# Modulated transformer block with windowed attention and expert-choice feed-forward layer

A Trainium2 kernel in raw Bass, and a series of changes to it. Each change is traced through the code, then its result is given.

The kernel runs one transformer block over 128 context and 512 latent tokens: modulation, attention over 80 head-and-tile units, routing, and 16 experts. SP streams weights in 4096-column units through six ring slots and two more in `reg2_qt`, PE does the matmuls and transposes into eight PSUM banks, and ACT does the exponentials, squares, Silu and copies out of PSUM. DVE does maxima, modulation, the `top_eight` rounds and the weighing of expert outputs, while Pool gathers each expert's rows by indirect DMA and scatters the results with an accumulating DMA. Order between engines and DMAs comes only from counting semaphores that the code raises and waits for by hand. Buffers such as `reg1`, `reg2_qt` and `kt` are reused by successive phases, so those waits also guard reuse.

## The inputs

The reference program's inputs, by name, type and shape:

~~~text
x_prompt: float32 [1, 128, 1024]
x_sample: float32 [1, 512, 1024]
cache_a_k: float32 [1, 1, 128, 2, 64]
cache_a_v: float32 [1, 1, 128, 2, 64]
cache_b_k: float32 [1, 1, 128, 2, 64]
cache_b_v: float32 [1, 1, 128, 2, 64]
c: float32 [1, 1024]
c_ctx: float32 [1024]
w_ada: float32 [1, 1024, 6144]
b_ada: float32 [1, 6144]
g_pre_attn: float32 [1, 1024]
w_in: float32 [1, 1024, 1536]
g_qa: float32 [1, 64]
g_ka: float32 [1, 64]
sink_b: float32 [1, 8]
w_out: float32 [1, 1024, 1024]
g_post_attn: float32 [1, 1024]
g_pre_ffn: float32 [1, 1024]
w_router: float32 [1, 1024, 16]
w_gate: float32 [1, 16, 1024, 1024]
w_up: float32 [1, 16, 1024, 1024]
w_down: float32 [1, 16, 1024, 1024]
g_post_ffn: float32 [1, 1024]
~~~

## The kernel

This version passes the check below. Parts that the changes do not touch are left out, as marked.

~~~python
from contextlib import ExitStack
import numpy as np
import concourse.bass as bass
from concourse import mybir
F32 = mybir.dt.float32
I32 = mybir.dt.int32
U32 = mybir.dt.uint32
ALU = mybir.AluOpType
ACT = mybir.ActivationFunctionType
AX = mybir.AxisListType
P = 128
D = 1024
KC = D // P
CTX = 128
LAT = 512
TILES = (CTX + LAT) // P
LT = LAT // P
TOK = CTX + LAT
DH = 64
HEADS = 8
PAIRS = HEADS // 2
E = 16
CAP_L = 2 * LAT // E
CAP_C = 2 * CTX // E
CPAD = 32
HALF = D // 2
QUART = D // 4
N_MOD = 6
EPS = 1e-6
SLOTS = 6
UNIT = 4096
NEG = -1e30
CTX_ROWS = 4 * CTX + 4 * (CPAD - CAP_C)
UNITS = ([("ada", m, h) for m in (0, 1) for h in (0, 1)] + [("win", s, 0) for s in range(3)]
         + [("ada", m, h) for m in (2, 3, 4, 5) for h in (0, 1)] + [("wout", 0, h) for h in (0, 1)])
UNIT_SLOT = [1, 2, 3, 4, 5, 0, 1, 2, 3, 4, 2, 3, 4, 2, 3, 4, 5]
ADA_AFTER = {2: 2, 5: 3, 8: 4, 11: 5}
MODS = (0, 1, 2, 3, 4, 5)
COLS = {0: 0, 1: 1, 3: 2, 4: 3}
OUT_ORDER = [1, 2, 3, 4, 0]
HEAD_UNITS = ([(0, h, t) for t in range(TILES) for h in range(HEADS)]
              + [(1, h, t) for t in OUT_ORDER for h in range(HEADS)])
A_UNITS = TILES * HEADS
OUT_STEPS = {2: (0, 3), 3: (3, 6), 4: (6, 9), 5: (9, 12), 6: (12, 14), 7: (14, 16)}
def slot_of(u):
    return UNIT_SLOT[u]
def unit_before(u, s):
    return max((v for v in range(u) if slot_of(v) == s), default=None)
def key_parts(g, t):
    if t == 0:
        return [(0, TOK, CTX)]
    if g == 0:
        return [(0, 0, 512), (512, 512, TOK - 512)]
    lo, hi = max(0, t - 2), min(LT - 1, t)
    return [(0, 0, CTX), (CTX, CTX + lo * P, (hi + 1 - lo) * P)]
def key_count(g, t):
    return sum(n for _, _, n in key_parts(g, t))
def value_blocks(g, t):
    if t == 0:
        return [4]
    if g == 0:
        return [-1, 0, 1, 2, 3]
    return [-1] + list(range(max(0, t - 2), min(LT - 1, t) + 1))
def build(nc, A, out):
    ctx = ExitStack()
    with ctx:
        def sb(name, n, dt=F32):
            return ctx.enter_context(nc.sbuf_tensor(name, [P, n], dt))
        def sem(name):
            return ctx.enter_context(nc.semaphore(name))
        def dram(name, shape):
            return nc.dram_tensor(name, shape, F32, kind="Internal").ap()
# ... lines 73 to 94 left out
        def ring_slot(s):
            if s >= SLOTS:
                return reg2_qt[:, (s - SLOTS) * UNIT:(s - SLOTS + 1) * UNIT]
            return ring[:, s * UNIT:(s + 1) * UNIT]
# ... lines 99 to 119 left out
        gate_rows = qt[:, 3072:3072 + 2 * D].rearrange("p (c n) -> p c n", c=2)
        cmod = colmod[:, :].rearrange("p (m c k) -> p m c k", m=4, c=2)
        modq = mod[:, :].rearrange("p (m n) -> p m n", m=N_MOD)
        ss1, ms1, rs1 = small[:, 0:5], small[:, 5:10], small[:, 10:15]
        sso, mso, rso = small[:, 15:20], small[:, 20:25], small[:, 25:30]
        ss2, ms2, rs2 = small[:, 30:35], small[:, 35:40], small[:, 40:45]
        ssh, msh, rsh = small[:, 45:53], small[:, 53:61], small[:, 61:69]
        mx, negm, den, rden, esink = (small[:, 69 + 2 * i:71 + 2 * i] for i in range(5))
        lmax, lsum, lrec = small[:, 80:85], small[:, 85:90], small[:, 90:95]
        ssf, msf, rsf = small[:, 95:100], small[:, 100:105], small[:, 105:110]
        logit = kt[:, 0:80].rearrange("p (t e) -> p t e", t=TILES)
        expl = kt[:, 80:160].rearrange("p (t e) -> p t e", t=TILES)
        aff = kt[0:E, 256:256 + TOK]
        vals_l, vals_c = kt[0:E, 1024:1024 + CAP_L], kt[0:E, 1088:1088 + CAP_C]
        idxu_l = kt[0:E, 1104:1104 + CAP_L].bitcast(U32)
        idxu_c = kt[0:E, 1168:1168 + CAP_C].bitcast(U32)
        idxf_l, idxf_c = kt[0:E, 1184:1184 + CAP_L], kt[0:E, 1248:1248 + CAP_C]
        lists = kt[0:E, 1280:1280 + 4 * P].rearrange("e (a r) -> e a r", a=4)
        row_l = kt[:, 1800:1800 + E + 1].bitcast(I32)
        row_c = kt[:, 1820:1820 + E + 1].bitcast(I32)
        g_l, g_c = kt[:, 1840:1840 + E], kt[:, 1856:1856 + E]
        get_l, get_c = kt[:, 1872:1873].bitcast(I32), kt[:, 1873:1874].bitcast(I32)
        put_l, put_c = kt[:, 1874:1875].bitcast(I32), kt[:, 1875:1876].bitcast(I32)
        xg_l, xg_c = reg1[:, 0:512], reg1[:, 512:768]
        xT_l = [v.rearrange("p (j h s) -> p j h s", j=4, h=2) for v in (reg1[:, 768:1280], kt[:, 2048:2560])]
        xT_c = [v.rearrange("p (j q s) -> p j q s", j=2, q=4) for v in (reg1[:, 1280:1536], kt[:, 2560:2816])]
        s_l, s_c = reg1[:, 1536:2048], reg1[:, 2048:2304]
        a_l, a_c = reg1[:, 2304:2816], reg1[:, 2816:3072]
        aT_l = reg1[:, 3072:3584].rearrange("p (j h s) -> p j h s", j=4, h=2)
        aT_c = reg1[:, 3584:3840].rearrange("p (j q s) -> p j q s", j=2, q=4)
        y_l, y_c = reg1[:, 3840:4352], reg1[:, 4352:4608]
        squares = x_in
        zeros = qt[:, 0:QUART]
        rows_l, rows_c = dram("rows_l", [2 * LAT, HALF]), dram("rows_c", [CTX_ROWS, QUART])
        sum_l, sum_c = dram("sum_l", [2 * LAT, HALF]), dram("sum_c", [CTX_ROWS, QUART])
        ps = ctx.enter_context(nc.psum_tensor("ps", [P, 8, 512], F32))
# ... lines 156 to 158 left out
        def scores_at(u):
            return two[u % 2] if u < A_UNITS else ps[:, u % 2, :]
# ... lines 161 to 203 left out
        N_EARLY = 6
        N_CONSTS = 17
        LOADS = [sum((2 if UNITS[v][:2] == ("win", 0) else 1) for v in range(len(UNITS)) if slot_of(v) == s)
# ... lines 207 to 209 left out
        def _(sp):
            sp.dma_start(cvec[:, :], A["c_columns"]).then_inc(cond_in, 16)
            freed = []
            n_half = n_ada = 0
# ... lines 214 to 224 left out
            for u, (kind, m, h) in enumerate(UNITS):
                dst = ring_slot(slot_of(u))
                before = unit_before(u, slot_of(u))
                if before is not None:
                    sp.wait_ge(*freed[before])
                if u == 2:
                    for t in range(TILES):
                        src = A["x_prompt"][0] if t == 0 else A["x_sample"][0, (t - 1) * P:t * P]
                        sp.dma_start(x_in[:, t, :], src).then_inc(x_loaded[t], 16)
                if kind == "ada":
                    src = A["w_ada"][0].rearrange("(p c) n -> p c n", c=KC)[:, 4 * h:4 * h + 4, m * D:(m + 1) * D]
                    sp.dma_start(dst.rearrange("p (c n) -> p c n", c=4), src).then_inc(slot_in[slot_of(u)], 16)
                elif kind == "win":
                    w = A["w_in"][0].rearrange("(c p) n -> p c n", p=P)
                    d = dst.rearrange("p (c n) -> p c n", c=KC)
                    if m == 0:
                        sp.dma_start(d[:, :, 0:256], w[:, :, 512:768]).then_inc(slot_in[slot_of(u)], 16)
                        sp.dma_start(d[:, :, 256:512], w[:, :, 1280:1536]).then_inc(slot_in[slot_of(u)], 16)
                    else:
                        first = 0 if m == 1 else 768
                        sp.dma_start(d, w[:, :, first:first + 512]).then_inc(slot_in[slot_of(u)], 16)
                else:
                    src = A["w_out"][0].rearrange("(c p) n -> p c n", p=P)[:, 4 * h:4 * h + 4, :]
                    sp.dma_start(dst.rearrange("p (c n) -> p c n", c=4), src).then_inc(slot_in[slot_of(u)], 16)
            sp.wait_ge(qkT_ready, 3 * TILES + 1)
            sp.wait_ge(ada_done, N_MOD)
            sp.dma_start(masks, A["window_masks"].rearrange("a p j -> p a j")).then_inc(masks_in, 16)
            for t in range(TILES):
                src = A["x_prompt"][0] if t == 0 else A["x_sample"][0, (t - 1) * P:t * P]
                sp.dma_start(xr[:, t, :], src).then_inc(x_again, 16)
            def expert_weight(e, kind, half, s):
                w = (A["w_gate"], A["w_up"], A["w_down"])[kind]
                src = w[0].rearrange("e (c p) n -> e p c n", p=P)[e][:, 4 * half:4 * half + 4, :]
                sp.dma_start(ring_slot(s).rearrange("p (c n) -> p c n", c=4), src).then_inc(slot_in[s], 16)
            for s in (1, 2, 3, 0, 4, 5):
                sp.wait_ge(*freed[unit_before(len(UNITS), s)])
                if s == 0:
                    sp.wait_ge(pv_done, len(HEAD_UNITS) // 2)
                expert_weight(0, s // 2, s % 2, s)
            sp.wait_ge(scores_done, len(HEAD_UNITS))
            sp.wait_ge(rows_stored, 16 * TILES)
            sp.wait_ge(xn_turned, 2 * TILES)
            for half in (0, 1):
                expert_weight(1, 0, half, SLOTS + half)
            def expert_loads(e, odd, last=False):
                for half, used in ((0, up_a), (1, up_b)):
                    sp.wait_ge(used, e)
                    expert_weight(e, 1, half, 2 + half)
                if not last:
                    for half, used in ((0, gate_a), (1, gate_b)):
                        sp.wait_ge(used, e)
                        expert_weight(e + 1, 0, half, half if odd else SLOTS + half)
                for half, used in ((0, down_a), (1, down_b)):
                    sp.wait_ge(used, e)
                    expert_weight(e, 2, half, 4 + half)
            with sp.Fori(0, E // 2 - 1) as pair:
                expert_loads(pair * 2 + 1, True)
                expert_loads(pair * 2 + 2, False)
            expert_loads(E - 1, True, last=True)
            sp.wait_ge(added_l, 16 * (E + 1))
            sp.wait_ge(added_c, 16 * (E + 1))
            for t in range(TILES):
                src = (sum_c[0:4 * CTX].rearrange("(p q) n -> p (q n)", q=4) if t == 0 else
                       sum_l[2 * (t - 1) * P:2 * t * P].rearrange("(p q) n -> p (q n)", q=2))
                sp.dma_start(total[:, t, :], src).then_inc(sum_in[t], 16)
        @block.tensor
        def _(pe):
            def landed(u):
                loads = sum((2 if UNITS[v][:2] == ("win", 0) else 1) for v in range(u + 1) if slot_of(v) == slot_of(u))
                pe.wait_ge(slot_in[slot_of(u)], 16 * loads)
            def unit_at(u, c):
                return ring_slot(slot_of(u)).rearrange("p (c n) -> p c n", c=c)
            ada_units = [u for u, x in enumerate(UNITS) if x[0] == "ada"]
            win_units = [u for u, x in enumerate(UNITS) if x[0] == "win"]
# ... lines 299 to 312 left out
            def mod_columns(n, m):
                pe.wait_ge(mod_ready, m + 1)
                if n:
                    pe.wait_ge(modcol_ready, n)
                for j in range(2):
                    last = pe.transpose(ps[:, 7, j * P:(j + 1) * P], modq[:, m, j * P:(j + 1) * P], ident[:, :])
                last.then_inc(modcol_done, 1)
# ... lines 320 to 323 left out
            def turn_x(c):
                if c >= 2:
                    pe.wait_ge(ht_ready, c - 1)
                    pe.wait_ge(htc_ready, c - 1)
                for t in range(TILES):
                    if c == 0:
                        pe.wait_ge(x_normed, t + 1)
                    o = ps[:, 5 + c % 2, 0:P] if t == 0 else ps[:, 2 + c % 2, (t - 1) * P:t * P]
                    last = pe.transpose(o, x_in[:, t, c * P:(c + 1) * P], ident[:, :])
                last.then_inc(xt_done, 1)
# ... lines 334 to 386 left out
            def scores(u):
                g, h, t = HEAD_UNITS[u]
                if u == 0:
                    pe.wait_ge(qkT_ready, 3 * TILES + 1)
                if u >= 2:
                    pe.wait_ge(exp_done, u - 1)
                for at, k0, n in key_parts(g, t):
                    last = pe.matmul(scores_at(u)[:, at:at + n], qT[:, 1 - g, h % 4, t * P:(t + 1) * P],
                                     kT[:, g, h // 4, k0:k0 + n], start=True, stop=True)
                last.then_inc(scores_done, 1)
            def turn_probs(u):
                g, h, t = HEAD_UNITS[u]
                pe.wait_ge(probs_ready, u + 1)
                if u == 0:
                    pe.wait_ge(mod_ready, N_MOD)
                if u:
                    pe.wait_ge(pT_ready, u)
                for b in range(key_count(g, t) // P):
                    last = pe.transpose(two[2][:, b * P:(b + 1) * P], probs[:, u % 2, b * P:(b + 1) * P], ident[:, :])
                last.then_inc(probs_turned, 1)
# ... lines 407 to 426 left out
            def cast_gate(n, r):
                cond, half = divmod(r, 2)
                k = 4 * n + r
                if n == 0:
                    bank = 2 + r % 2
                    if r == 0:
                        pe.wait_ge(gate_gained, 1)
                        pe.wait_ge(exp_done, A_UNITS)
                else:
                    bank = 4 + r % 2
                    if r == 0:
                        pe.wait_ge(gate_gained, 2)
                        pe.wait_ge(h2_ready, 2 * TILES)
                if r >= 2:
                    pe.wait_ge(gate_ready, k - 1)
                for q in (0, 1):
                    row = 32 * (2 * half + q) + cond
                    last = pe.matmul(ps[:, bank, q * QUART:(q + 1) * QUART],
                                     ident[:, row:row + 1].to_broadcast([P, P]), modq[:, (2, 5)[n], :],
                                     start=True, stop=True)
                last.then_inc(gate_cast, 1)
# ... lines 448 to 467 left out
            def turn_x1(o, half):
                t, n = OUT_ORDER[o], 2 * o + half
                after = o >= TILES - 2
                pe.wait_ge(xn_ready, o + 1)
                if 0 < n < 2 * TILES - 3:
                    pe.wait_ge(h2_ready, n)
                elif n == 2 * TILES - 3:
                    pe.wait_ge(pT_ready, n_units)
                elif n:
                    pe.wait_ge(h2_ready, n - 1)
                bank = 4 if after and half else 5
                for c in range(4):
                    last = pe.transpose(ps[:, bank, c * P:(c + 1) * P],
                                        xn[:, t, (4 * half + c) * P:(4 * half + c + 1) * P], ident[:, :])
                last.then_inc(xn_turned, 1)
            def route_logits(o):
                t = OUT_ORDER[o]
                pe.wait_ge(h2_ready, 2 * o + 2)
                if o == 0:
                    pe.wait_ge(attn_ready, n_units // 2)
                for c in range(KC):
                    last = pe.matmul(ps[:, 6 if t else 7, t * E:(t + 1) * E], h2T[:, c, t * P:(t + 1) * P],
                                     wr[:, c * E:(c + 1) * E], start=(c == 0), stop=(c == KC - 1))
                last.then_inc(router_done, 1)
            scores(0)
            scores(1)
# ... lines 494 to 507 left out
            project_out(4, 0, KC)
            for o in range(3):
                route_logits(o)
            turn_x1(3, 0)
            project_out(4, KC, KC + 4)
            turn_x1(3, 1)
            project_out(4, KC + 4, 2 * KC)
            route_logits(3)
            pe.wait_ge(aff_ready, 1)
            for t in range(1, TILES):
                last = pe.transpose(ps[0:E, 2, (t - 1) * P:t * P], expl[:, t, :], ident[:, :])
            last.then_inc(aff_turned, 1)
            turn_x1(4, 0)
            turn_x1(4, 1)
            route_logits(4)
            for r in range(4):
                cast_gate(1, r)
            pe.wait_ge(aff_ready, 2)
            pe.transpose(ps[0:E, 3, 0:P], expl[:, 0, :], ident[:, :]).then_inc(aff_turned, 1)
            pe.wait_ge(lists_ready, 1)
            for a in range(4):
                last = pe.transpose(ps[:, 7, a * E:(a + 1) * E], lists[:, a, :], ident[0:E, 0:E])
            last.then_inc(lists_turned, 1)
            G, U, GC, Y, YC, TX, TC, TA = (ps[:, b, :] for b in range(8))
            def turn_rows(n):
                pe.wait_ge(gathered_l, n * 16 + 16)
                pe.wait_ge(gathered_c, n * 16 + 16)
                for j in range(4):
                    pe.transpose(TX[:, j * P:(j + 1) * P], xg_l[:, j * P:(j + 1) * P], ident[:, :])
                for j in range(2):
                    last = pe.transpose(TC[:, j * P:(j + 1) * P], xg_c[:, j * P:(j + 1) * P], ident[:, :])
                last.then_inc(xe_turned, 1)
            def weight_in(s, e):
                pe.wait_ge(slot_in[s], e * 16 + 16 * (LOADS[s] + 1))
            def gate_in(half, pair, odd):
                if odd:
                    pe.wait_ge(slot_in[SLOTS + half], pair * 16 + 16)
                else:
                    pe.wait_ge(slot_in[half], pair * 16 + 16 * (LOADS[half] + 1))
            def product_l(s, o, x):
                w = ring_slot(s).rearrange("p (c n) -> p c n", c=4)
                hf = s % 2
                for j in range(4):
                    for n in (0, 1):
                        last = pe.matmul(o[64 * n:64 * n + 64, :], x[:, j, hf, :], w[:, j, n * HALF:(n + 1) * HALF],
                                         start=(hf == 0 and j == 0), stop=(hf == 1 and j == 3))
                return last
            def product_c(s, o, x):
                w = ring_slot(s).rearrange("p (c n) -> p c n", c=4)
                hf = s % 2
                for j in range(4):
                    c = 4 * hf + j
                    for q in range(4):
                        last = pe.matmul(o[32 * q:32 * q + 32, :], x[:, c % 2, c // 2, :],
                                         w[:, j, q * QUART:(q + 1) * QUART], start=(c == 0), stop=(c == KC - 1))
                return last
            pe.wait_ge(rows_ready, 1)
            pe.wait_ge(gate_ready, 8)
            turn_rows(0)
            def gate_product(pair, odd, half):
                gate_in(half, pair, odd)
                s = SLOTS * odd + half
                product_c(s, GC[:, 0:QUART], xT_c[odd])
                product_l(s, G, xT_l[odd]).then_inc((gate_a, gate_b)[half], 1)
            def expert(e, odd, following):
                weight_in(2, e)
                pe.wait_ge(silu_done, e * 2 + 2)
                product_c(2, GC[:, QUART:], xT_c[odd])
                product_l(2, U, xT_l[odd]).then_inc(up_a, 1)
                turn_rows(e + 1)
                weight_in(3, e)
                product_c(3, GC[:, QUART:], xT_c[odd]).then_inc(up_c, 1)
                product_l(3, U, xT_l[odd]).then_inc(up_b, 1)
                pe.wait_ge(act_c_ready, e + 1)
                if following:
                    pe.wait_ge(xe_ready, e + 2)
                    gate_product(*following, 0)
                for j in range(2):
                    last = pe.transpose(TC[:, QUART + j * P:QUART + (j + 1) * P], a_c[:, j * P:(j + 1) * P],
                                        ident[:, :])
                last.then_inc(act_c_turned, 1)
                pe.wait_ge(act_l_ready, e + 1)
                for j in range(4):
                    last = pe.transpose(TA[:, j * P:(j + 1) * P], a_l[:, j * P:(j + 1) * P], ident[:, :])
                last.then_inc(act_l_turned, 1)
                if following:
                    gate_product(*following, 1)
                pe.wait_ge(y_ready, e + 1)
                weight_in(4, e)
                pe.wait_ge(actT_c_ready, e + 1)
                product_c(4, YC[:, 0:QUART], aT_c)
                pe.wait_ge(actT_l_ready, e + 1)
                product_l(4, Y, aT_l).then_inc(down_a, 1)
                weight_in(5, e)
                product_c(5, YC[:, 0:QUART], aT_c)
                product_l(5, Y, aT_l).then_inc(down_b, 1)
            pe.wait_ge(xe_ready, 1)
            gate_product(0, 0, 0)
# ... lines 606 to 612 left out
        def _(act):
            n_loads = [0]
            def load(dst, src, **how):
                act.dma_start(dst, src, **how).then_inc(consts_in, 16)
                n_loads[0] += 1
            act.dma_start(ident[:, :], A["identity"]).then_inc(early_in, 16)
            act.dma_start(gpre[:, :], A["g_pre_columns"]).then_inc(early_in, 16)
            b_rows = A["b_ada"][0].rearrange("(m q n) -> q m n", m=N_MOD, q=4)
# ... lines 621 to 639 left out
            act.wait_ge(silu_cleared, 1)
            act.activation(silu[:, :, 0:2], cvec[:, :].rearrange("p (c k) -> p k c", c=2), ACT.Silu).then_inc(silu_ready, 1)
            for t in range(TILES):
                act.wait_ge(x_loaded[t], 16)
                act.activation(xn[:, t, :], x_in[:, t, :], ACT.Square, accum_out=ss1[:, t:t + 1]).then_inc(x_squared, 1)
            for t in range(TILES):
                act.wait_ge(x_rstd, t + 1)
                act.activation(x_in[:, t, :], x_in[:, t, :], ACT.Identity, scale=rs1[:, t:t + 1]).then_inc(x_normed, 1)
            act.wait_ge(modcol_ready, 2)
            for c in range(KC):
                act.wait_ge(xt_done, c + 1)
                act.activation(hT[:, c, 0:P], ps[:, 5 + c % 2, 0:P], ACT.Identity, bias=cmod[:, 0, 0, c:c + 1],
                               scale=cmod[:, 1, 0, c:c + 1]).then_inc(htc_ready, 1)
            for i in range(3 * TILES):
                s, t = divmod(i, TILES)
# ... lines 655 to 671 left out
            def exponentials(u):
                g, h, t = HEAD_UNITS[u]
                n = key_count(g, t)
                b = u % 2
                act.wait_ge(negmax_ready, u + 1)
                if u >= 2:
                    act.wait_ge(probs_turned, u - 1)
                if g:
                    act.activation(esink[:, b:b + 1], sink[:, h:h + 1], ACT.Exp, bias=negm[:, b:b + 1]).then_inc(sink_exp, 1)
                act.activation(probs[:, b, 0:n], scores_at(u)[:, 0:n], ACT.Exp, bias=negm[:, b:b + 1],
                               scale=DH ** -0.5, accum_out=den[:, b:b + 1]).then_inc(exp_done, 1)
            def copy_gate(n, r):
                cond, half = divmod(r, 2)
                act.wait_ge(gate_cast, 4 * n + r + 1)
                bank = (4 + r % 2) if n else (2 + r % 2)
                act.activation(gate_rows[:, cond, half * HALF:(half + 1) * HALF], ps[:, bank, :],
                               ACT.Copy).then_inc(gate_ready, 1)
            def square_out(o):
                t = OUT_ORDER[o]
                act.wait_ge(wout_done, o + 1)
                act.activation(xn[:, t, :].rearrange("p (a n) -> p a n", a=2), out_lat if t else out_ctx, ACT.Square,
                               accum_out=sso[:, t:t + 1]).then_inc(o_squared, 1)
            def square_x1(o):
                t = OUT_ORDER[o]
                act.wait_ge(x1_ready, o + 1)
                act.activation(xn[:, t, :], xr[:, t, :], ACT.Square, accum_out=ss2[:, t:t + 1]).then_inc(x1_squared, 1)
            def normalise_x1(o):
                t = OUT_ORDER[o]
                act.wait_ge(x1_rstd, o + 1)
                act.activation(xn[:, t, :], xr[:, t, :], ACT.Identity, scale=rs2[:, t:t + 1]).then_inc(xn_ready, 1)
            def store_rows(o):
                t = OUT_ORDER[o]
                act.wait_ge(xn_ready, o + 1)
                if t == 0:
                    act.dma_start(rows_c[0:4 * CTX].rearrange("(p q) n -> p (q n)", q=4), xn[:, 0, :]).then_inc(rows_stored, 16)
                else:
                    act.dma_start(rows_l[2 * (t - 1) * P:2 * t * P].rearrange("(p q) n -> p (q n)", q=2),
                                  xn[:, t, :]).then_inc(rows_stored, 16)
            exponentials(0)
            for u in range(n_units):
# ... lines 712 to 718 left out
                k = u // 2
                if k >= 2:
                    act.wait_ge(pv_done, k - 1)
                n = key_count(g, t)
                act.activation(pT[:, k % 2, u % 2, 0:n], two[2][:, 0:n], ACT.Copy).then_inc(pT_ready, 1)
                if o == 0 and j < 4:
                    copy_gate(0, j)
            for step in (square_out, square_x1, normalise_x1, store_rows):
                step(3)
            square_out(4)
            act.wait_ge(logits_ready, 1)
            act.activation(expl[:, 1:, :], logit[:, 1:, :], ACT.Exp).then_inc(logits_exp, 1)
            square_x1(4)
            normalise_x1(4)
            store_rows(4)
            act.wait_ge(logits_ready, 2)
            act.activation(expl[:, 0, :], logit[:, 0, :], ACT.Exp).then_inc(logits_exp, 1)
            for r in range(4):
                copy_gate(1, r)
            def silu_gate(e):
                act.wait_ge(gate_b, e + 1)
                act.activation(s_c, ps[:, 2, 0:QUART], ACT.Silu).then_inc(silu_done, 1)
                act.activation(s_l, ps[:, 0, :], ACT.Silu).then_inc(silu_done, 1)
            def copy_turned(e):
                act.wait_ge(act_c_turned, e + 1)
                act.activation(aT_c.rearrange("p j q s -> p (j q s)"), ps[:, 6, QUART:], ACT.Copy).then_inc(actT_c_ready, 1)
                act.wait_ge(act_l_turned, e + 1)
                act.activation(aT_l.rearrange("p j h s -> p (j h s)"), ps[:, 7, :], ACT.Copy).then_inc(actT_l_ready, 1)
            silu_gate(0)
            with act.Fori(0, E - 1) as e:
                copy_turned(e)
                silu_gate(e + 1)
            copy_turned(E - 1)
            for t in range(TILES):
                act.wait_ge(sum_in[t], 16)
                act.activation(squares[:, t, :], total[:, t, :], ACT.Square,
                               accum_out=ssf[:, t:t + 1]).then_inc(f_squared, 1)
            for t in range(TILES):
# ... lines 757 to 761 left out
        def _(dve):
            chain = [0]
            def link(ins):
                ins.then_inc(dve_step, 1)
                chain[0] += 1
                dve.wait_ge(dve_step, chain[0])
# ... lines 768 to 774 left out
            def columns(m):
                n = COLS[m]
                dve.wait_ge(modcol_done, n + 1)
                for cond in (0, 1):
                    dst = cmod[:, n, cond, :].rearrange("p (q j) -> p q j", j=2)
                    if n % 2 == 0:
                        last = dve.tensor_copy(dst, cols[:, :, :, cond])
                    else:
                        g = gpre[:, (n // 2) * KC:(n // 2 + 1) * KC].rearrange("p (q j) -> p q j", j=2)
                        last = dve.scalar_tensor_tensor(dst, cols[:, :, :, cond], 1.0, g, ALU.add, ALU.mult)
                last.then_inc(modcol_ready, 1)
# ... lines 786 to 821 left out
            def paired(x3):
                return x3.rearrange("p (s j) d -> p j s d", s=2)
            def same(x3):
                return x3
# ... lines 826 to 921 left out
            def attn_out(k):
                g, h, t = HEAD_UNITS[2 * k]
                dve.wait_ge(pv_done, k + 1)
                dve.tensor_copy(attnT[:, 4 * g + h // 2, t * P:(t + 1) * P],
                                ps[:, 6 + k % 2, 0:P]).then_inc(attn_ready, 1)
            def out_mean(o):
                t = OUT_ORDER[o]
                dve.wait_ge(o_squared, o + 1)
                dve.tensor_scalar(mso[:, t:t + 1], sso[:, t:t + 1], 1.0 / D, EPS, ALU.mult, ALU.add).then_inc(o_mean, 1)
            def gate_out(o):
                t = OUT_ORDER[o]
                dve.wait_ge(o_rstd, o + 1)
                if o == 0:
                    dve.wait_ge(gate_ready, 4)
                dve.scalar_tensor_tensor(xn[:, t, :].rearrange("p (a n) -> p a n", a=2), out_lat if t else out_ctx,
                                         rso[:, t:t + 1],
                                         gate_rows[:, min(t, 1), :].rearrange("p (a n) -> p a n", a=2),
                                         ALU.mult, ALU.mult).then_inc(o_scaled, 1)
            def add_out(o):
                t = OUT_ORDER[o]
                if o == 0:
                    dve.wait_ge(x_again, 16 * TILES)
                dve.wait_ge(o_scaled, o + 1)
                dve.tensor_tensor(xr[:, t, :], xr[:, t, :], xn[:, t, :], ALU.add).then_inc(x1_ready, 1)
            def x1_mean_of(o):
                t = OUT_ORDER[o]
                dve.wait_ge(x1_squared, o + 1)
                dve.tensor_scalar(ms2[:, t:t + 1], ss2[:, t:t + 1], 1.0 / D, EPS, ALU.mult, ALU.add).then_inc(x1_mean, 1)
            def modulate_x1(o, half):
                t = OUT_ORDER[o]
                cond, tt = min(t, 1), slice(t * P, (t + 1) * P)
                dve.wait_ge(xn_turned, 2 * o + half + 1)
                bank = 4 if o >= TILES - 2 and half else 5
                v = ps[:, bank, :].rearrange("p (c n) -> p c n", c=4)
                scale, shift = (cmod[:, m, cond, 4 * half:4 * half + 4].unsqueeze(2).to_broadcast([P, 4, P]) for m in (3, 2))
                link(dve.tensor_tensor(v, v, scale, ALU.mult))
                dve.tensor_tensor(h2T[:, 4 * half:4 * half + 4, tt], v, shift, ALU.add).then_inc(h2_ready, 1)
            maxima(0)
            for u in range(n_units):
# ... lines 961 to 992 left out
            modulate_x1(3, 1)
            def softmax(n, tiles, bank):
                k = tiles.stop - tiles.start
                lg = ps[:, bank, tiles.start * E:tiles.stop * E].rearrange("p (t e) -> p t e", t=k)
                wide = lambda v: v[:, tiles].unsqueeze(2).to_broadcast([P, k, E])
                link(dve.tensor_reduce(lmax[:, tiles], lg, AX.X, ALU.max))
                dve.tensor_tensor(logit[:, tiles, :], lg, wide(lmax), ALU.subtract).then_inc(logits_ready, 1)
                dve.wait_ge(logits_exp, n)
                link(dve.tensor_reduce(lsum[:, tiles], expl[:, tiles, :], AX.X, ALU.add))
                link(dve.reciprocal(lrec[:, tiles], lsum[:, tiles]))
                dve.tensor_tensor(expl[:, tiles, :], expl[:, tiles, :], wide(lrec), ALU.mult).then_inc(aff_ready, 1)
            def top_eight(vals, idx, part, r, cap):
                k = slice(8 * r, 8 * r + 8)
                link(dve.max(vals[:, k], part))
                link(dve.max_index(idx[:, k], vals[:, k], part))
                if 8 * r + 8 < cap:
                    link(dve.match_replace(part, vals[:, k], part, -1.0))
            dve.wait_ge(router_done, TILES - 1)
            softmax(1, slice(1, TILES), 6)
            dve.wait_ge(aff_turned, 1)
            link(dve.tensor_copy(aff[:, CTX:], ps[0:E, 2, :]))
            among = {0: lambda: out_mean(4), 1: lambda: gate_out(4), 2: lambda: add_out(4), 3: lambda: x1_mean_of(4),
                     5: lambda: (modulate_x1(4, 0), modulate_x1(4, 1))}
            for r in range(CAP_L // 8):
                top_eight(vals_l, idxu_l, aff[:, CTX:], r, CAP_L)
                if r in among:
                    among[r]()
            dve.wait_ge(router_done, TILES)
            softmax(2, slice(0, 1), 7)
            dve.wait_ge(aff_turned, 2)
            link(dve.tensor_copy(aff[:, 0:CTX], ps[0:E, 3, 0:CTX]))
            for r in range(CAP_C // 8):
                top_eight(vals_c, idxu_c, aff[:, 0:CTX], r, CAP_C)
            link(dve.tensor_copy(idxf_l, idxu_l))
            link(dve.tensor_copy(idxf_c, idxu_c))
            dve.wait_ge(pad_set, 3)
            for h in (0, 1):
                o = h * CAP_L
                dve.tensor_scalar(lists[:, 0, o:o + CAP_L], idxf_l, 2.0, float(h), ALU.mult, ALU.add)
                dve.tensor_copy(lists[:, 1, o:o + CAP_L], vals_l)
            for q in range(4):
                o = q * CPAD
                dve.tensor_scalar(lists[:, 2, o:o + CAP_C], idxf_c, 4.0, float(q), ALU.mult, ALU.add)
                last = dve.tensor_copy(lists[:, 3, o:o + CAP_C], vals_c)
            last.then_inc(lists_ready, 1)
            dve.wait_ge(lists_turned, 1)
            turned = ps[:, 7, 0:4 * E].rearrange("p (a e) -> p a e", a=4)
            dve.tensor_copy(row_l[:, 0:E], turned[:, 0, :])
            dve.tensor_copy(g_l, turned[:, 1, :]).then_inc(y_ready, 1)
            dve.tensor_copy(row_c[:, 0:E], turned[:, 2, :])
            dve.tensor_copy(g_c, turned[:, 3, :]).then_inc(rows_ready, 1)
            def modulate(n, odd):
                dve.wait_ge(xe_turned, n + 1)
                tx = ps[:, 5, :].rearrange("p (j h s) -> p j h s", j=4, h=2)
                tc = ps[:, 6, 0:QUART].rearrange("p (j q s) -> p j q s", j=2, q=4)
# ... lines 1048 to 1051 left out
                dve.tensor_tensor(xT_l[odd], tx, by_l[1], ALU.mult)
                dve.tensor_tensor(xT_c[odd], tc, by_c[1], ALU.mult).then_inc(xe_scaled, 1)
                dve.wait_ge(xe_scaled, n + 1)
                dve.tensor_tensor(xT_l[odd], xT_l[odd], by_l[0], ALU.add)
                dve.tensor_tensor(xT_c[odd], xT_c[odd], by_c[0], ALU.add).then_inc(xe_ready, 1)
            def activations(e):
                dve.wait_ge(up_c, e + 1)
                dve.wait_ge(silu_done, e * 2 + 2)
                dve.tensor_tensor(a_c, s_c, ps[:, 2, QUART:], ALU.mult).then_inc(act_c_ready, 1)
                dve.wait_ge(up_b, e + 1)
                dve.tensor_tensor(a_l, s_l, ps[:, 1, :], ALU.mult).then_inc(act_l_ready, 1)
            def weigh(e):
                dve.wait_ge(down_b, e + 1)
                dve.wait_ge(added_l, e * 16 + 16)
                dve.wait_ge(added_c, e * 16 + 16)
                dve.tensor_scalar(y_l, ps[:, 3, :], g_l[:, bass.ds(e, 1)], None, ALU.mult)
                dve.tensor_scalar(y_c, ps[:, 4, 0:QUART], g_c[:, bass.ds(e, 1)], None, ALU.mult).then_inc(y_ready, 1)
# ... lines 1069 to 1074 left out
            def last_gated(t):
                dve.wait_ge(f_squared, t + 1)
                dve.tensor_scalar(msf[:, t:t + 1], ssf[:, t:t + 1], 1.0 / D, EPS, ALU.mult, ALU.add).then_inc(f_mean, 1)
                dve.tensor_tensor(total[:, t, :], total[:, t, :], gate_rows[:, min(t, 1), :], ALU.mult).then_inc(f_gated, 1)
            def last_sum(t):
                dve.wait_ge(f_rstd, t + 1)
                dve.wait_ge(f_gated, t + 1)
                dve.scalar_tensor_tensor(total[:, t, :], total[:, t, :], rsf[:, t:t + 1], xr[:, t, :],
                                         ALU.mult, ALU.add).then_inc(f_ready, 1)
# ... lines 1084 to 1089 left out
        def _(pool):
            pool.memset(zeros, 0.0).then_inc(zeros_set, 1)
            pool.memset(kt[:, :], 0.0).then_inc(kt_cleared, 1)
            pool.wait_ge(mhalf_set, 1)
            def root(dst, mean, n, ready, done, count):
                pool.wait_ge(ready, count)
                pool.tensor_tensor(dst, mean, mhalf[:, 0:n], ALU.pow).then_inc(done, 1)
# ... lines 1097 to 1112 left out
            pool.iota(lists[:, 2, :].rearrange("e (q r) -> e q r", q=4)[:, :, CAP_C:], [[CPAD - CAP_C, 4], [1, CPAD - CAP_C]],
                      base=4 * CTX, channel_multiplier=0, allow_small_or_imprecise_dtypes=True).then_inc(pad_set, 1)
            pool.memset(lists[:, 3, :].rearrange("e (q r) -> e q r", q=4)[:, :, CAP_C:], 0.0).then_inc(pad_set, 1)
            pool.memset(kt[:, 1800:1840].bitcast(I32), 0).then_inc(pad_set, 1)
            def hold(pool):
                pool.tensor_tensor(held, mhalf[:, 0:1], mhalf[:, 1:2], ALU.add).then_inc(held_ops, 1)
            def gather(n):
                pool.tensor_copy(get_l, row_l[:, bass.ds(n, 1)])
                pool.tensor_copy(get_c, row_c[:, bass.ds(n, 1)]).then_inc(get_copied, 1)
                pool.wait_ge(get_copied, n + 1)
                hold(pool)
                pool.indirect_dma_start(xg_l, None, rows_l, bass.IndirectOffsetOnAxis(ap=get_l, axis=0))\
                    .then_inc(gathered_l, 16)
                pool.indirect_dma_start(xg_c, None, rows_c, bass.IndirectOffsetOnAxis(ap=get_c, axis=0))\
                    .then_inc(gathered_c, 16)
            pool.wait_ge(rows_ready, 1)
            pool.wait_ge(rows_stored, 16 * TILES)
            pool.wait_ge(pad_cleared, 16)
            gather(0)
            with pool.Fori(0, E) as e:
                pool.wait_ge(xe_turned, e + 1)
                gather(e + 1)
                pool.wait_ge(added_l, e * 16 + 16)
                pool.wait_ge(added_c, e * 16 + 16)
                pool.tensor_copy(put_l, row_l[:, bass.ds(e, 1)])
                pool.tensor_copy(put_c, row_c[:, bass.ds(e, 1)]).then_inc(put_copied, 1)
                pool.wait_ge(put_copied, e + 1)
                pool.wait_ge(y_ready, e + 2)
                hold(pool)
                pool.indirect_dma_start(sum_l, bass.IndirectOffsetOnAxis(ap=put_l, axis=0), y_l, None,
                                        compute_op=ALU.add).then_inc(added_l, 16)
                pool.indirect_dma_start(sum_c, bass.IndirectOffsetOnAxis(ap=put_c, axis=0), y_c, None,
                                        compute_op=ALU.add).then_inc(added_c, 16)
            pool.wait_ge(added_l, 16 * (E + 1))
            pool.wait_ge(added_c, 16 * (E + 1))
            for t in range(TILES):
                root(rsf[:, t:t + 1], msf[:, t:t + 1], 1, f_mean, f_rstd, t + 1)
_INS = ["x_prompt", "x_sample", "cache_a_k", "cache_a_v", "cache_b_k", "cache_b_v", "w_ada", "b_ada",
        "w_in", "g_qa", "g_ka", "sink_b", "w_out", "g_post_attn", "w_router", "w_gate",
        "w_up", "w_down", "g_post_ffn"]
_OUTS = [(1, CTX, D), (1, LAT, D)] + [(1, 1, CTX, 2, DH)] * 4
GRID_W = 64
ROPE_THETA = 10000.0
# ... lines 1156 to 1171 left out
def column_layouts(inputs):
    c = [np.asarray(inputs["c_ctx"]).reshape(P, KC), np.asarray(inputs["c"]).reshape(P, KC)]
    g = [np.asarray(inputs[n]).reshape(KC, P).T for n in ("g_pre_attn", "g_pre_ffn")]
    return {"c_columns": np.ascontiguousarray(np.concatenate(c, axis=1)),
            "g_pre_columns": np.ascontiguousarray(np.concatenate(g, axis=1))}
def kernel(**inputs):
# ... lines 1178 to 1182 left out
    for name, a in {**given, **column_layouts(inputs), **shape_constants()}.items():
        arrays[f"in_{name}"] = a
        handles[name] = nc.dram_tensor(f"in_{name}", a.shape, mybir.dt.from_np(a.dtype), kind="ExternalInput").ap()
    outs = [nc.dram_tensor(f"out_{i}", s, F32, kind="ExternalOutput").ap() for i, s in enumerate(_OUTS)]
# ... lines 1187 to 1190 left out
~~~

## The check

Each version is built for the chip and then run in the instruction-level simulator with its race detector on. The run must end, and the outputs must be finite and agree with the reference within bounds. A version can fail by a data race (a PSUM bank conflict among them), a semaphore race, a deadlock, NaN or inf, wrong values, a read of memory that it has not written, or a refusal by the build. The simulator fills memory that was never written with NaN and refuses most reads of bytes that still belong to an earlier tile.

## Change 1, to the kernel above

~~~diff
--- before.py
+++ after.py
@@ -263,7 +263,6 @@
                 expert_weight(0, s // 2, s % 2, s)
             sp.wait_ge(scores_done, len(HEAD_UNITS))
             sp.wait_ge(rows_stored, 16 * TILES)
-            sp.wait_ge(xn_turned, 2 * TILES)
             for half in (0, 1):
                 expert_weight(1, 0, half, SLOTS + half)
             def expert_loads(e, odd, last=False):
@@ -571,13 +570,13 @@
                 product_l(s, G, xT_l[odd]).then_inc((gate_a, gate_b)[half], 1)
             def expert(e, odd, following):
                 weight_in(2, e)
-                pe.wait_ge(silu_done, e * 2 + 2)
                 product_c(2, GC[:, QUART:], xT_c[odd])
                 product_l(2, U, xT_l[odd]).then_inc(up_a, 1)
                 turn_rows(e + 1)
                 weight_in(3, e)
                 product_c(3, GC[:, QUART:], xT_c[odd]).then_inc(up_c, 1)
                 product_l(3, U, xT_l[odd]).then_inc(up_b, 1)
+                pe.wait_ge(silu_done, e * 2 + 2)
                 pe.wait_ge(act_c_ready, e + 1)
                 if following:
                     pe.wait_ge(xe_ready, e + 2)
@@ -737,8 +736,8 @@
                 copy_gate(1, r)
             def silu_gate(e):
                 act.wait_ge(gate_b, e + 1)
+                act.activation(s_l, ps[:, 0, :], ACT.Silu).then_inc(silu_done, 1)
                 act.activation(s_c, ps[:, 2, 0:QUART], ACT.Silu).then_inc(silu_done, 1)
-                act.activation(s_l, ps[:, 0, :], ACT.Silu).then_inc(silu_done, 1)
             def copy_turned(e):
                 act.wait_ge(act_c_turned, e + 1)
                 act.activation(aT_c.rearrange("p j q s -> p (j q s)"), ps[:, 6, QUART:], ACT.Copy).then_inc(actT_c_ready, 1)
~~~

This drops SP's `xn_turned` wait before expert 1's gate loads, moves PE's `silu_done` wait in `expert` behind the up products, and swaps the two activations in `silu_gate`. Two things are to be checked: whether PE's writes to `GC[:, QUART:]` stay apart from ACT's read of `ps[:, 2, 0:QUART]`, and whether `turn_x1` has finished reading any `xn` bytes that slots `SLOTS` and `SLOTS + 1` overwrite.

`GC` is PSUM bank 2. `silu_gate(e)` waits for `gate_b` at e + 1 and now reads `ps[:, 2, 0:QUART]` second. PE, having raised that count, reaches `product_c(2, GC[:, QUART:], xT_c[odd])` without waiting for `silu_done`, which stands behind both up products. The columns differ, but one bank and quadrant may serve only one engine at a time, so the write and the read do not stay apart.

Another fault is met earlier. Slots 6 and 7 cover columns 0 to 8191 of `reg2_qt`. The line that places `xn` is left out, but `rows_stored` and `xn_turned` both count readers of `xn`, and the kernel waits for both just before these loads, which points to `xn` lying under these slots. `xn_ready` at 5 releases both `store_rows(4)`, which brings `rows_stored` to 80, and PE's `turn_x1(4, 0)`, which reads tile 0 of `xn`. The waits left just ahead of SP's load into slot 6 are for `rows_stored` at 80 and `scores_done` at 80, an attention count. Neither puts its write after those transposes.

Pool waits for the same 80 before `gather(0)`, which `turn_rows(0)` needs ahead of `expert(0)`. SP is therefore released onto `xn` before the bank 2 clash can start.

Verdict: it fails with a data race.

Result: the version failed with a data race.

~~~text
RaceCondition: Single-core race (core 0)
WRITE(reg2_qt) without proper synchronization with prior op READ(reg2_qt) which is PE instruction #1289, but this WRITE is only synchronized with PE instructions through #1288. The current op is SDMA packets on HWDGE queue of SP (qSPDynamicHW) engines 0,1,2,3,4,5,6,7,8,9,10,11,12,13,14,15 (#36 on engine 0).
Prior Instruction I-1949 :  PE Matmult wait:S[h2_ready]>=7 out=[dt.float32@ps_set+2560:[[4096, 128], [1, 128]]] in=[dt.float32@ident_set:[[128, 128], [1, 128]], dt.float32@reg2_qt_set:[[10240, 128], [1, 128]]] start_tensor_calc=True stop_tensor_calc=True is_transpose=True tile_size=(128, 128) tile_position=(0, 0) 
[cut]
~~~

## Change 2, to the kernel above

~~~diff
--- before.py
+++ after.py
@@ -266,21 +266,22 @@
             sp.wait_ge(xn_turned, 2 * TILES)
             for half in (0, 1):
                 expert_weight(1, 0, half, SLOTS + half)
-            def expert_loads(e, odd, last=False):
-                for half, used in ((0, up_a), (1, up_b)):
-                    sp.wait_ge(used, e)
-                    expert_weight(e, 1, half, 2 + half)
-                if not last:
-                    for half, used in ((0, gate_a), (1, gate_b)):
-                        sp.wait_ge(used, e)
-                        expert_weight(e + 1, 0, half, half if odd else SLOTS + half)
-                for half, used in ((0, down_a), (1, down_b)):
-                    sp.wait_ge(used, e)
-                    expert_weight(e, 2, half, 4 + half)
-            with sp.Fori(0, E // 2 - 1) as pair:
-                expert_loads(pair * 2 + 1, True)
-                expert_loads(pair * 2 + 2, False)
-            expert_loads(E - 1, True, last=True)
+            def refill(e, kind, odd=False):
+                used = ((gate_a, gate_b), (up_a, up_b), (down_a, down_b))[kind]
+                for half in (0, 1):
+                    sp.wait_ge(used[half], e - 1 if kind == 0 else e)
+                    expert_weight(e, kind, half, SLOTS + half if odd else 2 * kind + half)
+            refill(2, 0)
+            with sp.Fori(0, E // 2 - 2) as pair:
+                for odd in (0, 1):
+                    refill(pair * 2 + odd + 1, 1)
+                    refill(pair * 2 + odd + 3, 0, odd=not odd)
+                    refill(pair * 2 + odd + 1, 2)
+            for e in range(E - 3, E):
+                refill(e, 1)
+                if e + 2 < E:
+                    refill(e + 2, 0, odd=True)
+                refill(e, 2)
             sp.wait_ge(added_l, 16 * (E + 1))
             sp.wait_ge(added_c, 16 * (E + 1))
             for t in range(TILES):
@@ -520,10 +521,10 @@
             turn_x1(4, 0)
             turn_x1(4, 1)
             route_logits(4)
+            pe.wait_ge(aff_ready, 2)
+            pe.transpose(ps[0:E, 3, 0:P], expl[:, 0, :], ident[:, :]).then_inc(aff_turned, 1)
             for r in range(4):
                 cast_gate(1, r)
-            pe.wait_ge(aff_ready, 2)
-            pe.transpose(ps[0:E, 3, 0:P], expl[:, 0, :], ident[:, :]).then_inc(aff_turned, 1)
             pe.wait_ge(lists_ready, 1)
             for a in range(4):
                 last = pe.transpose(ps[:, 7, a * E:(a + 1) * E], lists[:, a, :], ident[0:E, 0:E])
~~~

This rewrites SP's expert weight loads around `refill`, fetching gate weights two experts ahead, and moves PE's context affinity transpose ahead of the second `cast_gate` round. Two things are to be checked: whether every `refill` waits for the last product reading its slot without needing a load issued later, and whether `aff_ready` can reach 2 before any `cast_gate(1, r)` has been issued.

`refill(e, 0)` waits for `gate_a` and `gate_b` at e - 1, the counts of expert e - 2, the last reader of the same slots: 0 and 1 for even e, 6 and 7 for odd. Up and down refills wait for count e, expert e - 1's products. Each increment sits on the last matmul of `product_l`, and matmuls complete in program order (the Trainium skill, "TensorE: Matmul & The Clock Gate").

At `refill(e, 1)`, SP has issued gate weights through e + 1 and up and down weights through e - 1. The step's waits, up e, gate e + 1 and down e, all fall inside `expert(e - 1)`, which needs gate weights only through e. So no wait needs a later load. Six trips cover experts 1 to 12 and the tail 13 to 15.

`softmax(2, slice(0, 1), 7)` raises `aff_ready` to 2. It needs `router_done` at 5, from `route_logits(4)` ahead of the moved wait, and `logits_exp` at 2, from an ACT exponential ahead of `copy_gate(1, r)`. DVE's `gate_out(4)` skips the `gate_ready` wait. No `cast_gate(1, r)` is needed.

Verdict: it passes the check.

Result: the version passed the check.

## Change 3, on top of change 2

~~~diff
--- before.py
+++ after.py
@@ -135,8 +135,8 @@
         idxu_c = kt[0:E, 1168:1168 + CAP_C].bitcast(U32)
         idxf_l, idxf_c = kt[0:E, 1184:1184 + CAP_L], kt[0:E, 1248:1248 + CAP_C]
         lists = kt[0:E, 1280:1280 + 4 * P].rearrange("e (a r) -> e a r", a=4)
-        row_l = kt[:, 1800:1800 + E + 1].bitcast(I32)
-        row_c = kt[:, 1820:1820 + E + 1].bitcast(I32)
+        row_l = kt[:, 1800:1800 + E + 2].bitcast(I32)
+        row_c = kt[:, 1820:1820 + E + 2].bitcast(I32)
         g_l, g_c = kt[:, 1840:1840 + E], kt[:, 1856:1856 + E]
         get_l, get_c = kt[:, 1872:1873].bitcast(I32), kt[:, 1873:1874].bitcast(I32)
         put_l, put_c = kt[:, 1874:1875].bitcast(I32), kt[:, 1875:1876].bitcast(I32)
@@ -732,14 +732,21 @@
             square_x1(4)
             normalise_x1(4)
             store_rows(4)
+            for half in (0, 1):
+                act.wait_ge(xn_turned, 2 * TILES - 1 + half)
+                for c in range(4):
+                    k = 4 * half + c
+                    last = act.activation(h2T[:, k, 0:P], ps[:, 5 - half, c * P:(c + 1) * P], ACT.Identity,
+                                          bias=cmod[:, 2, 0, k:k + 1], scale=cmod[:, 3, 0, k:k + 1])
+                last.then_inc(h2_ready, 1)
             act.wait_ge(logits_ready, 2)
             act.activation(expl[:, 0, :], logit[:, 0, :], ACT.Exp).then_inc(logits_exp, 1)
             for r in range(4):
                 copy_gate(1, r)
             def silu_gate(e):
                 act.wait_ge(gate_b, e + 1)
+                act.activation(s_l, ps[:, 0, :], ACT.Silu).then_inc(silu_done, 1)
                 act.activation(s_c, ps[:, 2, 0:QUART], ACT.Silu).then_inc(silu_done, 1)
-                act.activation(s_l, ps[:, 0, :], ACT.Silu).then_inc(silu_done, 1)
             def copy_turned(e):
                 act.wait_ge(act_c_turned, e + 1)
                 act.activation(aT_c.rearrange("p j q s -> p (j q s)"), ps[:, 6, QUART:], ACT.Copy).then_inc(actT_c_ready, 1)
@@ -1012,14 +1019,15 @@
             softmax(1, slice(1, TILES), 6)
             dve.wait_ge(aff_turned, 1)
             link(dve.tensor_copy(aff[:, CTX:], ps[0:E, 2, :]))
-            among = {0: lambda: out_mean(4), 1: lambda: gate_out(4), 2: lambda: add_out(4), 3: lambda: x1_mean_of(4),
-                     5: lambda: (modulate_x1(4, 0), modulate_x1(4, 1))}
+            def context_softmax():
+                dve.wait_ge(router_done, TILES)
+                softmax(2, slice(0, 1), 7)
+            among = {0: (lambda: gate_out(4), lambda: add_out(4)), 1: (lambda: x1_mean_of(4),), 5: (context_softmax,)}
+            out_mean(4)
             for r in range(CAP_L // 8):
                 top_eight(vals_l, idxu_l, aff[:, CTX:], r, CAP_L)
-                if r in among:
-                    among[r]()
-            dve.wait_ge(router_done, TILES)
-            softmax(2, slice(0, 1), 7)
+                for step in among.get(r, ()):
+                    step()
             dve.wait_ge(aff_turned, 2)
             link(dve.tensor_copy(aff[:, 0:CTX], ps[0:E, 3, 0:CTX]))
             for r in range(CAP_C // 8):
@@ -1130,9 +1138,11 @@
             pool.wait_ge(rows_stored, 16 * TILES)
             pool.wait_ge(pad_cleared, 16)
             gather(0)
+            pool.wait_ge(xe_turned, 1)
+            gather(1)
             with pool.Fori(0, E) as e:
-                pool.wait_ge(xe_turned, e + 1)
-                gather(e + 1)
+                pool.wait_ge(xe_turned, e + 2)
+                gather(e + 2)
                 pool.wait_ge(added_l, e * 16 + 16)
                 pool.wait_ge(added_c, e * 16 + 16)
                 pool.tensor_copy(put_l, row_l[:, bass.ds(e, 1)])
~~~

This moves the context tile's modulation to ACT, swaps the `silu_gate` activations, runs the context softmax among the `top_eight` rounds, and gathers one expert further ahead. Two things are to be checked: whether ACT's `h2_ready` increments follow all of DVE's and mark a complete `h2T`, and whether each `gather(e + 2)` leaves `xg_l` and `xg_c` intact until `turn_rows` has read them.

Without `modulate_x1(4, ...)`, DVE raises `h2_ready` 8 times, four tiles of two halves. ACT waits for `xn_turned` at 9 and 10, which PE raises in `turn_x1(4, 0)` and `turn_x1(4, 1)`, after `route_logits(3)` has waited for `h2_ready` at 8. ACT's increments are therefore counts 9 and 10. Each sits on the fourth activation of a half in a strict FIFO queue. Half 0 reads bank 5 and half 1 bank 4, where `turn_x1` wrote them, and together they fill k = 0 to 7 of `h2T[:, k, 0:P]`. `route_logits(4)` waits for 10, a complete tile. `context_softmax` in round 5 can follow, since DVE's last input to this chain, `x1_mean_of(4)`, came in round 1.

`turn_rows(n)` raises `xe_turned` to n + 1 on its last transpose. Pool waits for 1 before `gather(1)` and for e + 2 before `gather(e + 2)`, so `turn_rows(e + 1)` has read `xg_l` and `xg_c` first. The last trip needs 17, which `turn_rows(16)` in `expert(15)` gives. `gather(17)` reads column 17 of 18, zeroed by Pool's memset of `kt[:, 1800:1840]`.

Verdict: it passes the check.

Result: the version passed the check.

## Change 4, to the kernel above

~~~diff
--- before.py
+++ after.py
@@ -571,7 +571,6 @@
                 product_l(s, G, xT_l[odd]).then_inc((gate_a, gate_b)[half], 1)
             def expert(e, odd, following):
                 weight_in(2, e)
-                pe.wait_ge(silu_done, e * 2 + 2)
                 product_c(2, GC[:, QUART:], xT_c[odd])
                 product_l(2, U, xT_l[odd]).then_inc(up_a, 1)
                 turn_rows(e + 1)
@@ -737,8 +736,8 @@
                 copy_gate(1, r)
             def silu_gate(e):
                 act.wait_ge(gate_b, e + 1)
+                act.activation(s_l, ps[:, 0, :], ACT.Silu).then_inc(silu_done, 1)
                 act.activation(s_c, ps[:, 2, 0:QUART], ACT.Silu).then_inc(silu_done, 1)
-                act.activation(s_l, ps[:, 0, :], ACT.Silu).then_inc(silu_done, 1)
             def copy_turned(e):
                 act.wait_ge(act_c_turned, e + 1)
                 act.activation(aT_c.rearrange("p j q s -> p (j q s)"), ps[:, 6, QUART:], ACT.Copy).then_inc(actT_c_ready, 1)
~~~

This removes PE's `silu_done` wait from `expert` and makes `silu_gate` compute `s_l` before `s_c`. Two things are to be checked: whether PE's `product_c(2, ...)` into `GC[:, QUART:]` stays ordered after ACT's read of `ps[:, 2, 0:QUART]` in the same bank, and whether the `act_c_ready` wait keeps the next `gate_product` off `G` and `GC` until both activations have read them.

`silu_gate(e)` waits for `gate_b` at e + 1, raised by the last matmul of the gate product's second half. It then reads bank 0 for `s_l`, and only afterwards `ps[:, 2, 0:QUART]` for `s_c`. In `expert(e)`, PE waits for `weight_in(2, e)`, a count of SP's loads into slot 2, and then runs `product_c(2, GC[:, QUART:], xT_c[odd])`. Its 16 matmuls write columns 256 to 511 of bank 2 in all four quadrants. Neither wait mentions the other engine's access: once `gate_b` is up, PE can write bank 2 while ACT works on `s_l` or reads `s_c`.

The columns are disjoint, but the Trainium skill's "PSUM — Partial Sum Buffer" makes bank and quadrant the unit, and a colliding read returns wrong data on the chip. The order between the two is missing.

At the second place, DVE's `activations(e)` waits for `silu_done` at 2e + 2, both activations, before it raises `act_c_ready` to e + 1. PE waits for that before `gate_product(*following, 0)`, so `G` and the gate half of `GC` are kept. The clash is the up product in bank 2.

Verdict: it fails with a data race.

Result: the version failed with a data race.

~~~text
PsumBankConflict: PSUM bank conflict (core 0): Activation READ(ps) and the earlier PE WRITE(ps) both use PSUM bank 2, partitions 0-31, and nothing orders them: the earlier instruction is PE instruction #1380 and engine Activation is only synchronized with PE instructions through #1371. Two engines may not access one 2048-byte PSUM bank within the same 32-partition quadrant at the same time, reads included and whether or not their bytes overlap (here partitions 0-31 on PE and 0-127 on Activation): the bank is one single-ported RAM per partition and the hardware does not arbitrate. On trn2 the NEFF runs to completion and NRT reports TRAINIUM_NC_ERROR_TYPE_PSUM_COLLISION (NRT_EXEC_COMPLETED_WITH_ERR, code 1004), a colliding read can return corrupted data and a colliding Activation or DVE write is mostly dropped; measured for every pairing of a PE write, an Activation read or write and a DVE read or write in one block, clean across quadrants and across banks. Order the two with a semaphore wait, or put them on different banks. (neuron-cc's scheduler fences such pairs, in a pass concourse does not run; Tile serializes the accesses to each PSUM bank.)
[cut]
~~~

## Change 5, to the kernel above

~~~diff
--- before.py
+++ after.py
@@ -135,8 +135,8 @@
         idxu_c = kt[0:E, 1168:1168 + CAP_C].bitcast(U32)
         idxf_l, idxf_c = kt[0:E, 1184:1184 + CAP_L], kt[0:E, 1248:1248 + CAP_C]
         lists = kt[0:E, 1280:1280 + 4 * P].rearrange("e (a r) -> e a r", a=4)
-        row_l = kt[:, 1800:1800 + E + 1].bitcast(I32)
-        row_c = kt[:, 1820:1820 + E + 1].bitcast(I32)
+        row_l = kt[:, 1800:1800 + E + 2].bitcast(I32)
+        row_c = kt[:, 1820:1820 + E + 2].bitcast(I32)
         g_l, g_c = kt[:, 1840:1840 + E], kt[:, 1856:1856 + E]
         get_l, get_c = kt[:, 1872:1873].bitcast(I32), kt[:, 1873:1874].bitcast(I32)
         put_l, put_c = kt[:, 1874:1875].bitcast(I32), kt[:, 1875:1876].bitcast(I32)
@@ -520,10 +520,10 @@
             turn_x1(4, 0)
             turn_x1(4, 1)
             route_logits(4)
+            pe.wait_ge(aff_ready, 2)
+            pe.transpose(ps[0:E, 3, 0:P], expl[:, 0, :], ident[:, :]).then_inc(aff_turned, 1)
             for r in range(4):
                 cast_gate(1, r)
-            pe.wait_ge(aff_ready, 2)
-            pe.transpose(ps[0:E, 3, 0:P], expl[:, 0, :], ident[:, :]).then_inc(aff_turned, 1)
             pe.wait_ge(lists_ready, 1)
             for a in range(4):
                 last = pe.transpose(ps[:, 7, a * E:(a + 1) * E], lists[:, a, :], ident[0:E, 0:E])
@@ -731,6 +731,13 @@
             square_x1(4)
             normalise_x1(4)
             store_rows(4)
+            for half in (0, 1):
+                act.wait_ge(xn_turned, 2 * TILES - 1 + half)
+                for c in range(4):
+                    k = 4 * half + c
+                    last = act.activation(h2T[:, k, 0:P], ps[:, 5 - half, c * P:(c + 1) * P], ACT.Identity,
+                                          bias=cmod[:, 2, 0, k:k + 1], scale=cmod[:, 3, 0, k:k + 1])
+                last.then_inc(h2_ready, 1)
             act.wait_ge(logits_ready, 2)
             act.activation(expl[:, 0, :], logit[:, 0, :], ACT.Exp).then_inc(logits_exp, 1)
             for r in range(4):
@@ -1011,14 +1018,15 @@
             softmax(1, slice(1, TILES), 6)
             dve.wait_ge(aff_turned, 1)
             link(dve.tensor_copy(aff[:, CTX:], ps[0:E, 2, :]))
-            among = {0: lambda: out_mean(4), 1: lambda: gate_out(4), 2: lambda: add_out(4), 3: lambda: x1_mean_of(4),
-                     5: lambda: (modulate_x1(4, 0), modulate_x1(4, 1))}
+            def context_softmax():
+                dve.wait_ge(router_done, TILES)
+                softmax(2, slice(0, 1), 7)
+            among = {0: (lambda: gate_out(4), lambda: add_out(4)), 1: (lambda: x1_mean_of(4),), 5: (context_softmax,)}
+            out_mean(4)
             for r in range(CAP_L // 8):
                 top_eight(vals_l, idxu_l, aff[:, CTX:], r, CAP_L)
-                if r in among:
-                    among[r]()
-            dve.wait_ge(router_done, TILES)
-            softmax(2, slice(0, 1), 7)
+                for step in among.get(r, ()):
+                    step()
             dve.wait_ge(aff_turned, 2)
             link(dve.tensor_copy(aff[:, 0:CTX], ps[0:E, 3, 0:CTX]))
             for r in range(CAP_C // 8):
@@ -1129,9 +1137,11 @@
             pool.wait_ge(rows_stored, 16 * TILES)
             pool.wait_ge(pad_cleared, 16)
             gather(0)
+            pool.wait_ge(xe_turned, 1)
+            gather(1)
             with pool.Fori(0, E) as e:
-                pool.wait_ge(xe_turned, e + 1)
-                gather(e + 1)
+                pool.wait_ge(xe_turned, e + 2)
+                gather(e + 2)
                 pool.wait_ge(added_l, e * 16 + 16)
                 pool.wait_ge(added_c, e * 16 + 16)
                 pool.tensor_copy(put_l, row_l[:, bass.ds(e, 1)])
~~~

This moves the context tile's modulation to ACT, runs its softmax among the `top_eight` rounds, transposes its affinities before `cast_gate`, and gathers one expert further ahead. Two things are to be checked: whether the waits on `h2_ready`, `router_done`, `logits_exp` and `aff_ready` form no cycle across ACT, PE and DVE, and whether Pool's `xe_turned` waits protect `xg_l` and `xg_c` from each early `gather`.

DVE issues `gate_out(4)` and `add_out(4)` after round 0 and `x1_mean_of(4)` after round 1, before it waits in `context_softmax` after round 5. ACT can then finish `normalise_x1(4)`, and PE turns both halves, raising `xn_turned` to 9 and 10. ACT's new activations add two to the 8 `h2_ready` counts that DVE's four remaining tiles give, which makes the 10 that `route_logits(4)` needs. `router_done` reaches 5, DVE raises `logits_ready` to 2, and ACT's exponential raises `logits_exp` to 2. DVE then raises `aff_ready` to 2 for PE's transpose. On ACT the exponential precedes `copy_gate(1, r)`, and on PE the transpose precedes `cast_gate(1, r)`, so no step waits for a later one and no cycle closes.

`gather(n)` rewrites `xg_l` and `xg_c` and the index columns `get_l` and `get_c`. Ahead of it Pool waits for `xe_turned` at n: 1 before `gather(1)`, e + 2 in the loop. Count n comes from the last transpose of `turn_rows(n - 1)`, which itself waited for `gathered_l` and `gathered_c` at 16n. So the previous gather has landed and been read before any of these bytes change.

Verdict: it passes the check.

Result: the version passed the check.

## Change 6, to the kernel above

~~~diff
--- before.py
+++ after.py
@@ -135,8 +135,8 @@
         idxu_c = kt[0:E, 1168:1168 + CAP_C].bitcast(U32)
         idxf_l, idxf_c = kt[0:E, 1184:1184 + CAP_L], kt[0:E, 1248:1248 + CAP_C]
         lists = kt[0:E, 1280:1280 + 4 * P].rearrange("e (a r) -> e a r", a=4)
-        row_l = kt[:, 1800:1800 + E + 1].bitcast(I32)
-        row_c = kt[:, 1820:1820 + E + 1].bitcast(I32)
+        row_l = kt[:, 1800:1800 + E + 2].bitcast(I32)
+        row_c = kt[:, 1820:1820 + E + 2].bitcast(I32)
         g_l, g_c = kt[:, 1840:1840 + E], kt[:, 1856:1856 + E]
         get_l, get_c = kt[:, 1872:1873].bitcast(I32), kt[:, 1873:1874].bitcast(I32)
         put_l, put_c = kt[:, 1874:1875].bitcast(I32), kt[:, 1875:1876].bitcast(I32)
@@ -520,10 +520,10 @@
             turn_x1(4, 0)
             turn_x1(4, 1)
             route_logits(4)
+            pe.wait_ge(aff_ready, 2)
+            pe.transpose(ps[0:E, 3, 0:P], expl[:, 0, :], ident[:, :]).then_inc(aff_turned, 1)
             for r in range(4):
                 cast_gate(1, r)
-            pe.wait_ge(aff_ready, 2)
-            pe.transpose(ps[0:E, 3, 0:P], expl[:, 0, :], ident[:, :]).then_inc(aff_turned, 1)
             pe.wait_ge(lists_ready, 1)
             for a in range(4):
                 last = pe.transpose(ps[:, 7, a * E:(a + 1) * E], lists[:, a, :], ident[0:E, 0:E])
@@ -1129,9 +1129,11 @@
             pool.wait_ge(rows_stored, 16 * TILES)
             pool.wait_ge(pad_cleared, 16)
             gather(0)
+            pool.wait_ge(xe_turned, 1)
+            gather(1)
             with pool.Fori(0, E) as e:
-                pool.wait_ge(xe_turned, e + 1)
-                gather(e + 1)
+                pool.wait_ge(xe_turned, e + 2)
+                gather(e + 2)
                 pool.wait_ge(added_l, e * 16 + 16)
                 pool.wait_ge(added_c, e * 16 + 16)
                 pool.tensor_copy(put_l, row_l[:, bass.ds(e, 1)])
~~~

This gathers expert rows one expert further ahead, widens `row_l` and `row_c` by a column, and moves the context affinity transpose before the second `cast_gate` round. Two things are to be checked: whether PE can raise `xe_turned` to `e + 2` without the scatter that Pool issues after that wait, and whether the final `gather` reads initialised indices and writes `xg_l` and `xg_c` while nothing else uses those bytes.

In trip e Pool waits for `xe_turned` at e + 2, which `turn_rows(e + 1)` raises inside `expert(e)`. That call needs `gathered_l` and `gathered_c` at 16(e + 2), from `gather(e + 1)`, issued one trip earlier or before the loop when e is 0. Scatter e waits for `y_ready` at e + 2, raised by `weigh(e)` after `down_b` at e + 1, and PE reaches that product only after `turn_rows(e + 1)`. PE's own `y_ready` wait in `expert(e)` is for e + 1 and also comes later. The count therefore rises without scatter e.

The last trip issues `gather(17)`. `row_l` and `row_c` now have 18 columns, `kt` 1800 to 1817 and 1820 to 1837. Pool's memset zeroes 1800 to 1839 and DVE fills only `0:E`, so column 17 names row 0. `turn_rows(16)` has raised 17, and the other printed slices of `reg1` start at 768 or above. Scatter 15 is issued later: all 16 SWDGE engines post its count, each after that engine's earlier writes (the Trainium skill, "DMA: Bandwidth & Descriptors"). So `added_l` at 272 covers this gather before `total` is loaded.

Verdict: it passes the check.

Result: the version passed the check.

## Change 7, on top of change 6

~~~diff
--- before.py
+++ after.py
@@ -520,10 +520,10 @@
             turn_x1(4, 0)
             turn_x1(4, 1)
             route_logits(4)
+            for r in range(4):
+                cast_gate(1, r)
             pe.wait_ge(aff_ready, 2)
             pe.transpose(ps[0:E, 3, 0:P], expl[:, 0, :], ident[:, :]).then_inc(aff_turned, 1)
-            for r in range(4):
-                cast_gate(1, r)
             pe.wait_ge(lists_ready, 1)
             for a in range(4):
                 last = pe.transpose(ps[:, 7, a * E:(a + 1) * E], lists[:, a, :], ident[0:E, 0:E])
@@ -731,6 +731,13 @@
             square_x1(4)
             normalise_x1(4)
             store_rows(4)
+            for half in (0, 1):
+                act.wait_ge(xn_turned, 2 * TILES - 1 + half)
+                for c in range(4):
+                    k = 4 * half + c
+                    last = act.activation(h2T[:, k, 0:P], ps[:, 5 - half, c * P:(c + 1) * P], ACT.Identity,
+                                          bias=cmod[:, 2, 0, k:k + 1], scale=cmod[:, 3, 0, k:k + 1])
+                last.then_inc(h2_ready, 1)
             act.wait_ge(logits_ready, 2)
             act.activation(expl[:, 0, :], logit[:, 0, :], ACT.Exp).then_inc(logits_exp, 1)
             for r in range(4):
~~~

This puts the context affinity transpose back after the second `cast_gate` round and adds ACT activations that write the context tile's `h2T` from PSUM banks 5 and 4. Two things are to be checked: whether those banks and `h2T[:, :, 0:P]` are ordered between ACT's activations and DVE's `modulate_x1(4, ...)`, and whether each `h2_ready` count PE waits for still stands for finished `h2T` halves.

`turn_x1(4, 0)` writes the context tile's first half to bank 5 and raises `xn_turned` to 9. ACT's new loop waits for 9 and reads `ps[:, 5 - half, c * P:(c + 1) * P]`, bank 5, in four activations. DVE still runs `modulate_x1(4, 0)` after round 5, also waits for 9, and multiplies bank 5 in place with `link(dve.tensor_tensor(v, v, scale, ALU.mult))`. DVE's last wait on ACT is for `x1_squared` at 5, and through `xn_turned` it follows `xn_ready` at 5; ACT raises both before these activations. One increment releases both engines, and no line orders them on bank 5. ACT can also read values that DVE has already scaled, so the result on a chip could be wrong, and both write `h2T[:, 0:4, 0:P]`.

`h2_ready` stands at 8 after the four latent tiles. DVE's two halves and ACT's two halves now add four, reaching 12. `route_logits(4)` and `cast_gate(1, 0)` wait for 10, which ACT's half 0 and DVE's half 0 can supply while half 1 is unfinished. The count no longer stands for ten finished halves. This second fault is met later, because each of those increments follows accesses to bank 5 that are already unordered.

Verdict: it fails with a data race.

Result: the version failed with a data race.

~~~text
PsumBankConflict: PSUM bank conflict (core 0): DVE READ(ps) and the earlier Activation READ(ps) both use PSUM bank 5, partitions 0-31, and nothing orders them: the earlier instruction is Activation instruction #300 and engine DVE is only synchronized with Activation instructions through #295. Two engines may not access one 2048-byte PSUM bank within the same 32-partition quadrant at the same time, reads included and whether or not their bytes overlap (here partitions 0-127 on Activation and 0-127 on DVE): the bank is one single-ported RAM per partition and the hardware does not arbitrate. On trn2 the NEFF runs to completion and NRT reports TRAINIUM_NC_ERROR_TYPE_PSUM_COLLISION (NRT_EXEC_COMPLETED_WITH_ERR, code 1004), a colliding read can return corrupted data and a colliding Activation or DVE write is mostly dropped; measured for every pairing of a PE write, an Activation read or write and a DVE read or write in one block, clean across quadrants and across banks. Order the two with a semaphore wait, or put them on different banks. (neuron-cc's scheduler fences such pairs, in a pass concourse does not run; Tile serializes the accesses to each PSUM bank.)
[cut]
~~~
